# A change to a kernel

A Trainium2 kernel in raw Bass. Each change is traced through the code before it is run; then its result is given, and at the end why.

## The inputs

From the reference program:

~~~python
D_MODEL = 1024
BATCH = 1
SEQ = 256
DEPTH = 1
CHUNK = 64
HEAD_DIM = 64
N_HEADS_SB = 4
N_HEADS_CH = 8
CONV_CH = 256
CONV_WIDTH = 3
N_PREV_CHUNKS = 8
BAND = (N_PREV_CHUNKS + 1) * CHUNK
REL_CLIP = 128
Q_BLOCK = 128
D_SB = N_HEADS_SB * HEAD_DIM
D_CH = N_HEADS_CH * HEAD_DIM
D_MIX = D_SB + D_CH + CONV_CH
D_IN = 3 * D_SB + 3 * D_CH + 3 * CONV_CH
N_OUT_GROUPS = D_MIX // HEAD_DIM
D_FF = ((8 * D_MODEL // 3 + 255) // 256) * 256
EPS = 1e-6
GMLP_WIDTH = 768
GMLP_GROUPS = 4
GMLP_GROUP_DIM = GMLP_WIDTH // GMLP_GROUPS
GMLP_CHUNK = 128
HEADS_PER_GROUP = 4
DILATED_GROUPS = ((128, 1), (512, 4), (2048, 16))
N_ATTN_GROUPS = 3
N_ATTN_HEADS = N_ATTN_GROUPS * HEADS_PER_GROUP
ATTN_WIDTH = N_ATTN_HEADS * HEAD_DIM
ATTN_OUT_WIDTH = HEADS_PER_GROUP * HEAD_DIM
ATTN_BLOCK = 128
ROPE_THETA = 500000.0
ROT_DIM = HEAD_DIM // 4
N_BRANCHES = 2
IN_WIDTH = 2 * GMLP_WIDTH + 3 * ATTN_WIDTH + N_BRANCHES * D_MODEL
D_FF_2 = 2816
_drawn_inputs = setup_inputs
def setup_inputs(seed=0):
    out = dict(first_inputs(seed))
    for name, value in second_inputs(seed + 1).items():
        if name != "x":
            out[name + "_2"] = value
    return out
def setup_inputs(seed=0):
    import zlib
    import numpy as np
    out = dict(_drawn_inputs(seed))
    spreads = {}
    factors = {'q_norm_w': 4.219,
     'k_norm_w': 5.337,
     'out_norm_w': 3.388,
     'ffn_norm_w': 4.665,
     'mix_norm_g_2': 7.198,
     'gmlp_norm_g_2': 27.676,
     'ffn_norm_g_2': 16.537,
     'conv_b_2': 47.222,
     'final_norm_g_2': 8.111,
     'b_spatial_2': 3.419}
    for name, (base, spread) in spreads.items():
        noise = np.random.default_rng([zlib.crc32(name.encode()), seed]).standard_normal(out[name].shape)
        drawn = base * np.exp(spread * noise) if base else spread * noise
        out[name] = __import__('jax').numpy.asarray(drawn.astype(out[name].dtype))
    for name, factor in factors.items():
        out[name] = (out[name] * factor).astype(out[name].dtype)
    return out
~~~

## The kernel

This version passes the check below. Parts that the changes do not touch are left out, as marked.

~~~python
import concourse.bass as bass
from concourse import mybir
import numpy as np
F32 = mybir.dt.float32
F32R = mybir.dt.float32r
I32 = mybir.dt.int32
ALU = mybir.AluOpType
ACT = mybir.ActivationFunctionType
AX = mybir.AxisListType
D = 1024
FF = 2816
NF = FF // 128
KT = D // 128
EPS = 1e-6
BIG = 1.0e30
HOLD = 4
WARM = 10
UNIT = 1024
GROUPS_1 = [(0, 512), (512, 256), (768, 512), (1280, 512), (1792, 512)]
CONV_COLS = [2560, 2816, 2688, 2944, 2304, 2432]
GROUPS_2 = [(1536, 512), (2048, 256), (2304, 512), (2816, 256), (3072, 512), (3584, 256),
            (768, 512), (1280, 256)]
GATES_AHEAD = 2
GATE_COLS = 3840
V_AN, V_ON, V_QK, V_CW, V_GG, V_C2, V_CB, V_N = 0, 8, 16, 18, 24, 30, 96, 118
MAGIC = 1.5 * 2.0 ** 23
TWO_PI = 6.283185307179586
TP_HI = round(TWO_PI * 1024) / 1024
TP_LO = TWO_PI - TP_HI
PI_32 = 3.1415925
INV_FREQ = [1.0, 0.1939227432012558, 0.03760603070259094, 0.007292664609849453, 0.0014142135623842478,
            0.00027424818836152554, 5.3182957344688475e-05, 1.0313385246263351e-05]
TURNS = {8: -1.6105975943630455, 16: 2.3772461169130457, 24: -0.8939688666801969}
def split_angle(v):
    hi = round(TURNS[v] * 1024) / 1024
    return hi, TURNS[v] - hi
def ffn_steps():
    steps = [("up", 0)]
    for f in range(NF):
        steps.append(("gu" if f >= 4 else "g", f))
        if 0 <= f - 2 < NF - HOLD:
            steps.append(("dn", f - 2))
    return steps + [("dn", f) for f in range(NF - HOLD, NF)]
def merge_steps():
    steps = [("gate", d) for d in range(GATES_AHEAD)]
    for d in range(KT):
        if d + GATES_AHEAD < KT:
            steps.append(("gate", d + GATES_AHEAD))
        steps.append(("br", d))
        if 0 <= d - HOLD:
            steps.append(("out", d - HOLD))
    return steps + [("out", d) for d in range(KT - HOLD, KT)]
def weight_units():
    units = []
    def tiles(name, c0):
        units.append([(name, k, c0, 128) for k in range(KT)])
    def groups(name, cols):
        for c0, w in cols:
            per = UNIT // w
            for k in range(0, KT, per):
                units.append([(name, k + i, c0, w) for i in range(per)])
    def ffn(gate, up, up0, down):
        for what, f in ffn_steps():
            if what == "up":
                groups(up, [(up0, 512)])
            elif what == "dn":
                units.append([(down, f, 0, D)])
            else:
                tiles(gate, f * 128)
                if what == "gu":
                    tiles(up, up0 + f * 128)
# ... lines 72 to 91 left out
class Queue:
    def __init__(self, sem):
        self.sem, self.count, self.ops, self.seen = sem, 0, [], {}
    def wait(self, *tokens):
        for sem, value in tokens:
            if self.seen.get(sem.name, 0) < value:
                self.seen[sem.name] = value
                self.ops.append((None, sem, value))
    def __call__(self, fn, *tokens, inc=True):
        self.wait(*tokens)
        self.ops.append([fn, inc])
        if inc:
            self.count += 1
            return (self.sem, self.count)
    def mark(self):
        if not self.ops[-1][1]:
            self.ops[-1][1] = True
            self.count += 1
        return (self.sem, self.count)
    def dma(self, sem, value, fn, *tokens):
        self.wait(*tokens)
        self.ops.append((fn, sem))
        return (sem, value)
    def play(self, eng):
        for op in self.ops:
            if op[0] is None:
                eng.wait_ge(op[1], op[2])
            elif op[1] is True:
                op[0](eng).then_inc(self.sem, 1)
            elif op[1] is False:
                op[0](eng)
            else:
                op[0](eng).then_inc(op[1], 16)
def two_block_program(nc, T, out):
    units = weight_units()
    NU = len(units)
    NR, NH, LA = 4, 7, 5
    def at(off, name, shape, dt=F32):
        return nc.alloc_sbuf_tensor_at(name, shape, dt, offset=off)
    class Arena:
        def __init__(self, lo, hi=229360):
            self.lo, self.hi = lo, hi
        def __call__(self, name, shape, dt=F32):
            off, n = self.lo, 4
            for s in shape[1:]:
                n *= s
            self.lo = off + (n + 31) // 32 * 32
            assert self.lo <= self.hi, (name, self.lo, self.hi)
            return at(off, name, shape, dt)
    M = Arena(16512)
# ... lines 142 to 145 left out
    xa_at = M.lo
    xa_h = M("xa_h", [128, KT, 256], F32R)
    xa_l = M("xa_l", [128, KT, 256], F32R)
    xb_at = M.lo
    xb_h = M("xb_h", [128, KT, 256], F32R)
# ... lines 151 to 168 left out
    pb = [nc.alloc_psum_tensor(f"bank{i}", [128, 512], F32) for i in range(8)]
    def semaphore(name):
        return nc.alloc_semaphore(f"s_{name}")
    sraw = [semaphore(f"raw{i}") for i in range(NR)]
    P, A, V, G = [Queue(semaphore(n)) for n in ("pe", "act", "dve", "pool")]
    S = Queue(None)
    def mm(o, l, r, start, stop, *w, inc=False):
        return P(lambda e: e.matmul(o, l, r, start=start, stop=stop), *w, inc=inc)
    def mm3(o, lh, ll, rh, rl, first, last, *w):
        mm(o, lh, rh, first, False, *w)
        mm(o, lh, rl, False, False)
        mm(o, ll, rh, False, last)
    def tr(o, i):
        P(lambda e: e.transpose(o, i, ident[:, :]), id_tok, inc=False)
    def act(o, i, f, *w, **kw):
        return A(lambda e: e.activation(o, i, f, **kw), *w)
    def copy(o, i, *w, **kw):
        return act(o, i, ACT.Copy, *w, **kw)
    def vcopy(o, i, *w):
        return V(lambda e: e.tensor_copy(o, i), *w)
    def tt(q, o, a, b, op, *w):
        return q(lambda e: e.tensor_tensor(out=o, in0=a, in1=b, op=op), *w)
    def ts(q, o, a, s1, s2, op0, op1, *w):
        if op1 is None:
            return q(lambda e: e.tensor_scalar(o, a, s1, None, op0=op0), *w)
        return q(lambda e: e.tensor_scalar(o, a, s1, s2, op0=op0, op1=op1), *w)
    def stt(o, a, s, b, op0, op1, *w):
        return V(lambda e: e.scalar_tensor_tensor(out=o, in0=a, scalar=s, in1=b, op0=op0, op1=op1), *w)
    def rsum(o, i, *w):
        return V(lambda e: e.tensor_reduce(o, i, AX.X, ALU.add), *w)
    def low(o, src, hi, *w):
        return tt(V, o, src, hi.bitcast(F32), ALU.subtract, *w)
    def low_gain(o, src, gain, hi, *w):
        return stt(o, src, gain, hi.bitcast(F32), ALU.mult, ALU.subtract, *w)
    def memset(o, v, *w):
        return G(lambda e: e.memset(o, v), *w)
    def select(o, pattern, op, fill, base, cm, *w):
        return G(lambda e: e.affine_select(out=o, in_=o, compare_op=op, fill=fill, base=base,
                                           pattern=pattern, channel_multiplier=cm), *w)
    def inv_sqrt(o, i, n, *w):
        return tt(G, o, i, half[:, 0:n], ALU.pow, half_tok, *w)
    def flat(ap):
        return ap.rearrange("p a b -> p (a b)")
    def by64(ap):
        return ap.rearrange("p (g d) -> p g d", d=64)
    def over64(ap):
        return ap.unsqueeze(2).broadcast_to([128, ap.shape[1], 64])
    weights = {"split": 0, "load": 0, "unit": 0, "hold": False}
    raw_tok, whi_tok, wlo_tok, wfree = {}, {}, {}, {}
    loads = [0] * NR
    def load_to(c):
        while weights["load"] <= min(c, NU // 2 - 1):
            n = weights["load"]
            slot = raw[n % NR]
            split_before = [wlo_tok[2 * (n - NR) + 1]] if n >= NR else []
            loads[n % NR] += 1
            tok = S.dma(sraw[n % NR], 16 * loads[n % NR],
                        lambda e, n=n, slot=slot: e.dma_start(slot[:, :], T["w"][n]), *split_before)
            raw_tok[2 * n], raw_tok[2 * n + 1] = tok, tok
            weights["load"] += 1
    def load_halves(u):
        c = u // 2
        for i in range(2):
            o = slice(u % 2 * UNIT + i * 512, u % 2 * UNIT + i * 512 + 512)
            raw_tok[u, i] = S.dma(semaphore(f"first{u}{i}"), 16,
                                  lambda e, o=o: e.dma_start(raw[c][:, o], T["w"][c][:, o]))
        weights["load"] = c + 1
    def load_unit(u):
        c, o = u // 2, slice(u % 2 * UNIT, u % 2 * UNIT + UNIT)
        raw_tok[u] = S.dma(semaphore(f"first{u}"), 16, lambda e: e.dma_start(raw[c][:, o], T["w"][c][:, o]))
        weights["load"] = c + 1
    def split_half(u, i):
        o = slice(i * 512, i * 512 + 512)
        src = raw[u // 2][:, u % 2 * UNIT + i * 512:u % 2 * UNIT + i * 512 + 512]
        h, l = whi[u][:, o], wlo[u][:, o]
        whi_tok[u, i] = copy(h, src, raw_tok[u, i])
        wlo_tok[u, i] = wlo_tok[u] = low(l, src, h, whi_tok[u, i])
        weights["split"] = u + 1
    def split_to(u):
        while weights["split"] <= min(u, NU - 1) and not weights["hold"]:
            n = weights["split"]
            if n >= NH and n - NH not in wfree:
                return
            c = n // 2
# ... lines 253 to 260 left out
    def next_units(n):
        weights["unit"] += n
        return list(range(weights["unit"] - n, weights["unit"]))
    def unit(u):
        split_to(u + LA)
        P.wait(wlo_tok[u])
        return whi[u % NH], wlo[u % NH]
    def release(u):
        wfree[u] = P.mark()
        return wfree[u]
    bank_free = {i: [] for i in range(8)}
    def token_unit(u, ts_, xh, xl, banks, ready):
        h, l = unit(u)
        w = units[u][0][3]
        for t in ts_:
            for i, (_, k, _, _) in enumerate(units[u]):
                first = bank_free[banks[t]] if k == 0 else []
                mm3(pb[banks[t]][:, 0:w], xh[:, k, t * 128:t * 128 + 128], xl[:, k, t * 128:t * 128 + 128],
                    h[:, i * w:(i + 1) * w], l[:, i * w:(i + 1) * w], k == 0, k == KT - 1, *first, *ready(k, t))
    def feature_unit(u, bank, c0, t0, t1, xh, xl, ready):
        h, l = unit(u)
        for k in range(KT):
            first = bank_free[bank] if k == 0 else []
            mm3(pb[bank][:, c0:c0 + t1 - t0], h[:, k * 128:k * 128 + 128], l[:, k * 128:k * 128 + 128],
                xh[:, k, t0:t1], xl[:, k, t0:t1], k == 0, k == KT - 1, *first, *ready(k))
    acc_tok = {}
    def out_unit(u, ts_, lh, ll, first, last, *w, halves=(0, 1)):
        h, l = unit(u)
        for t in ts_:
            for hf in halves:
                bank = 4 + 2 * t + hf
                mm3(pb[bank][:, :], lh[:, t * 128:t * 128 + 128], ll[:, t * 128:t * 128 + 128],
                    h[:, hf * 512:hf * 512 + 512], l[:, hf * 512:hf * 512 + 512], first, last,
                    *(bank_free[bank] if first else []), *w)
                if last:
                    acc_tok[t, hf] = P.mark()
    gain_tok, norm_tok = {}, {"x": [], "xn0": [], "xn1": [], "dst": []}
    ld_row = [semaphore(f"row{i}") for i in range(2)]
    rows = [0, 0]
    def load_gain(slot, name, *w):
        rows[slot] += 1
        gain_tok[name] = S.dma(ld_row[slot], 16 * rows[slot], lambda e: e.dma_start(
            gains[slot][:, :], T[name].broadcast_to([128, D])), *w)
    def add_norm(t, slot, name, to):
# ... lines 305 to 315 left out
        for hf in range(2):
            c = slice(hf * 512, hf * 512 + 512)
            norm_tok[t, hf] = stt(to[:, c], xres[:, t, c], rstd[:, t:t + 1], gains[slot][:, c], ALU.mult, ALU.mult,
                                  g, gain_tok[name])
    def norm_transposes(t, dh, dl):
        for hf in range(2):
            bank = 2 + hf
            P.wait(norm_tok[t, hf], *bank_free[bank])
            for i in range(4):
                c = hf * 512 + i * 128
# ... lines 326 to 367 left out
    ld = {n: semaphore(n) for n in ("vec", "x", "bias", "ws", "bb", "pos")}
    vec_tok = S.dma(ld["vec"], 16, lambda e: e.dma_start(vec[:, :], T["vec"]))
    xt_tok = []
    for k in range(0, KT, 2):
        tok = S.dma(semaphore(f"xt{k}"), 16, lambda e, k=k: e.dma_start(xt[:, k:k + 2, :], T["xt"][:, k:k + 2, :]))
# ... lines 373 to 380 left out
    N = Arena(phase)
# ... lines 382 to 392 left out
    bias = N("bias", [128, 8, 256])
# ... lines 394 to 404 left out
    den = N("den", [128, 16])
# ... lines 406 to 418 left out
    qkg_tok = ts(G, qkg[:, :], qkg[:, :], -0.125, None, ALU.mult, None, g)
    P.wait(one_tok)
    for _ in range(WARM):
        mm(pb[6][:, 0:128], ones[:, :], ones[:, :], True, True)
# ... lines 423 to 429 left out
    def first_group(w, banks):
        for k in range(KT):
            u, o = k // 2, slice(k % 2 * 512, k % 2 * 512 + 512)
            h, l = whi[u][:, o], wlo[u][:, o]
            parts = ((xa_h, h, (xhi_tok[k], whi_tok[u, k % 2])), (xa_l, h, (xtok[k],)), (xa_h, l, (wlo_tok[u, k % 2],)))
            for i, (x, m, toks) in enumerate(parts):
                for t in range(2):
                    mm(pb[banks[t]][:, :], x[:, k, t * 128:t * 128 + 128], m, k == 0 and i == 0, k == KT - 1 and i == 2, *toks)
            if k % 2 == 1:
                release(u)
                split_to(LA)
# ... lines 441 to 445 left out
    def rms_1():
        P.wait(sq_tok, one_tok)
        for t in range(2):
            mm(pb[7][:, t:t + 1], xsq[:, 0, t * 128:t * 128 + 128], ones[:, 0:1], True, True)
        v = ts(V, mean[:, 0:2], pb[7][:, 0:2], 1.0 / D, EPS, ALU.mult, ALU.add, P.mark())
        bank_free[7] = [v]
        return inv_sqrt(rstd[:, 0:2], mean[:, 0:2], 2, v)
    sb = {}
    def sb_transposes():
        P.wait(*sb["qk"])
        for half_, bank in ((0, 4), (1, 5)):
            for b in range(2):
# ... lines 458 to 467 left out
    def sb_score(h):
        b, p0, bank = h // 2, 64 * (h % 2), 4 + h % 2
        zm, sp, _, _ = wk[4 * (h % 2):4 * (h % 2) + 4]
        used_before = sb.get(("out", h - 2), [])
        q, k = qta[p0:p0 + 64, b, :], kta[p0:p0 + 64, b, :]
        mm(pb[bank][:, 0:256], k[:, 0:128], q, True, True, sb["qT"], sb["kT"], *bank_free[bank])
        p = mm(pb[bank][:, 256:384], k[:, 128:256], q[:, 128:256], True, True, inc=True)
        v = tt(V, zm[:, :], pb[bank][:, 0:384], flat(sbmask[:, :, :]), ALU.add, p, sbm_tok, *used_before)
        bank_free[bank] = [v]
        a = act(sp[:, :], zm[:, :], ACT.Abs, v)
        a = act(sp[:, :], sp[:, :], ACT.Exp, a, scale=-1.0)
        sb["sp", h] = act(sp[:, :], sp[:, :], ACT.Ln, a, bias=1.0)
    def sb_logs(h):
        zm, sp, L, gm = wk[4 * (h % 2):4 * (h % 2) + 4]
        sb["L", h] = stt(L[:, :], zm[:, :], 0.0, sp[:, :], ALU.max, ALU.add, sb["sp", h])
        sb["g", h] = stt(gm[:, :], zm[:, :], 0.0, sp[:, :], ALU.min, ALU.subtract)
    def sb_after(h):
        _, _, L, gm = wk[4 * (h % 2):4 * (h % 2) + 4]
        mm(pb[6][:, 0:256], tri[:, :], L[:, 0:256], True, False, sb["L", h], tri_tok, neg_tok, *bank_free[6])
        mm(pb[6][:, 128:256], negs[:, :], L[:, 256:384], False, True)
        p = mm(pb[6][:, 256:384], tri[:, :], L[:, 256:384], True, True, inc=True)
        v = tt(V, gm[:, :], pb[6][:, 0:384], gm[:, :], ALU.add, p, sb["g", h])
        bank_free[6] = [v]
        sb["w", h] = act(gm[:, :], gm[:, :], ACT.Exp, v)
    def sb_out(h):
        gm = wk[4 * (h % 2) + 3]
        c = slice(h * 64, h * 64 + 64)
        o0, o1 = pb[7][:, h * 64:h * 64 + 64], pb[7][:, 256 + h * 64:256 + h * 64 + 64]
        mm(o0, gm[:, 0:128], va[:, 0, c], True, True, sb["w", h], *sb["v"], *bank_free[7])
        mm(o1, gm[:, 128:256], va[:, 0, c], True, False)
        sb["out", h] = [mm(o1, gm[:, 256:384], va[:, 1, c], False, True, inc=True)]
    finishes = [0]
    sq_free, ytok = {0: [], 1: []}, {}
    def finish(bank, kt, ptok, den_col=None, den_tok=None):
        n = finishes[0]
        finishes[0] += 1
# ... lines 504 to 514 left out
        def scaled():
            v.append(tt(V, by64(y[:, :]), by64(src), over64(r8), ALU.mult, g, stok))
        def transposed():
            P.wait(*v)
            for b in range(2):
                for t in range(2):
                    c, i = b * 256 + t * 128, t * 256 + b * 128
                    tr(pb[bank][:, c:c + 128], y[:, i:i + 128])
            p = P.mark()
            gn = [vec[:, V_ON + kt + b:V_ON + kt + b + 1] for b in range(2)]
            for b in range(2):
                a = copy(xb_h[:, kt + b, :], pb[bank][:, b * 256:b * 256 + 256], p, scale=gn[b])
            for b in range(2):
                ytok[kt + b] = low_gain(xb_l[:, kt + b, :], pb[bank][:, b * 256:b * 256 + 256], gn[b],
                                        xb_h[:, kt + b, :], a)
            bank_free[bank] = [ytok[kt + 1]]
        return scaled, transposed
    ch = {}
    def head_norm(x, toks, n):
        m, r = hst[:, n, 0, :], hst[:, n, 1, :]
        for t in range(2):
            s2 = sq[t]
            a = act(s2[:, :], x[:, t, :], ACT.Square, toks[t], *sq_free[t], scale=0.125)
            v = rsum(m[:, 8 * t:8 * t + 8], by64(s2[:, :]), a)
            sq_free[t] = [v]
        g = ts(G, m, m, EPS, None, ALU.add, None, v)
        g = inv_sqrt(r, m, 16, g)
        return lambda: [tt(V, by64(x[:, t, :]), by64(x[:, t, :]), over64(r[:, 8 * t:8 * t + 8]), ALU.mult, g)
                        for t in range(2)]
    def ch_transposes(src, dst, toks, what):
        P.wait(*toks)
        for hf in range(2):
            bank = 4 + hf
            P.wait(*bank_free[bank])
            for b in range(2):
                for t in range(2):
# ... lines 551 to 560 left out
        b, p0, bank, s = h // 2, 64 * (h % 2), 4 + h % 2, wk[h % 4]
        used_before = ch["T", h - 4] if h >= 4 else sb["out", 2] + sb["out", 3]
# ... lines 563 to 565 left out
        for c0, c1, m0, t in ((0, 256, 0, 1), (256, 384, 128, 0)):
# ... lines 567 to 572 left out
        bank_free[bank] = [v]
    def ch_probs(h):
        bank, s, pt = 6 + h % 2, wk[h % 4], wk[4 + h % 4]
        used_before = ch["out", h - 4] if h >= 4 else sb["out", 2] + sb["out", 3]
        P.wait(ch["e", h], *bank_free[bank])
        for i in range(3):
            tr(pb[bank][:, i * 128:i * 128 + 128], s[:, i * 128:i * 128 + 128])
        p = P.mark()
        ch["T", h] = [p]
        ch["pT", h] = copy(pt[:, :], pb[bank][:, 0:384], p, *used_before)
        bank_free[bank] = [ch["pT", h]]
    def ch_out(h):
        bank, pt, c, o = 2 + h // 4, wk[4 + h % 4], slice(h * 64, h * 64 + 64), (h % 4) * 64
        o0, o1 = pb[bank][:, o:o + 64], pb[bank][:, 256 + o:256 + o + 64]
        mm(o1, pt[:, 0:128], vb[:, 0, c], True, False, ch["pT", h], *ch["v"], *bank_free[bank])
        mm(o1, pt[:, 128:256], vb[:, 1, c], False, True)
        ch["out", h] = [mm(o0, pt[:, 256:384], vb[:, 0, c], True, True, inc=True)]
    def ch_finish(g):
        v = V(lambda e: e.reciprocal(rden[:, g * 8:g * 8 + 8], den[:, g * 8:g * 8 + 8]), ch["e", 4 * g + 3])
        return finish(2 + g, 2 + 2 * g, ch["out", 4 * g + 3][0], 8 * g, v)
    cv = {}
    def conv_unit(n):
        bank, c0, ft, u = [0, 0, 1, 1, 0, 0][n], 256 * (n % 2), n // 2, next_units(1)[0]
# ... lines 596 to 607 left out
        elif n in (4, 5):
# ... lines 609 to 615 left out
    def rstd_rows():
        v = [ts(V, dgr[:, t, :], ident[:, :], rstd[:, t:t + 1], None, ALU.mult, None, id_tok, *rstd_tok)
             for t in range(2)]
        def rows():
            P.wait(*v, one_tok, *bank_free[7])
            for t in range(2):
                mm(pb[7][:, t * 128:t * 128 + 128], ones[:, :], dgr[:, t, :], True, True)
            a = copy(rbc[:, :], pb[7][:, 0:256], P.mark())
            bank_free[7] = [a]
            cv["r2bc"] = act(r2bc[:, :], rbc[:, :], ACT.Square, a)
        return rows
# ... lines 627 to 662 left out
    def sb_step(n):
        if 0 <= n - 2 < 4:
            sb_out(n - 2)
        if 0 <= n - 1 < 4:
            sb_after(n - 1)
        if n < 4:
            sb_score(n)
            sb_logs(n)
# ... lines 671 to 732 left out
    def mix_1(k):
        return us[k], xb_h[:, k, :], xb_l[:, k, :], [ytok[k]]
    for k in range(KT - HOLD):
# ... lines 736 to 740 left out
        elif k == 1:
            P.wait(cv["out"], *bank_free[1])
            for t in range(2):
                for ft in range(2):
# ... lines 745 to 753 left out
    def ffn(xh, xl, activation, slot, name, dst, between=lambda f: None):
# ... lines 755 to 762 left out
        done, htok, utok = {}, {}, []
        def gated(f, p):
            g, x, h, l, bank = ga[f % 2], hx[f % 2], hh[f % 6][:, :], hl[f % 6][:, :], (f + 2) % 4
            a = activation(f, g, bank, p)
            u = uf[:, f, :] if f < 4 else pb[bank][:, 256:512]
            v = tt(V, x[:, :], u, g[:, :], ALU.mult, a, *(utok if f < 4 else []))
            bank_free[bank] = [v]
            a = copy(h, x[:, :], v, *([done[f - 6]] if f >= 6 else []))
            htok[f] = low(l, x[:, :], h, a)
            between(f)
        def down(f):
            return hh[f % 6], hl[f % 6], [htok[f]]
        def ready(k, t=1):
            return [norm_tok["T", t, k // 4]]
        def up_transposes():
            for i in range(2):
                P.wait(*xtoks, *bank_free[i])
                for f in range(2):
                    for t in range(2):
                        c = f * 256 + t * 128
                        tr(pb[i][:, c:c + 128], ux[t][:, (2 * i + f) * 128:(2 * i + f) * 128 + 128])
                utok.append(copy(flat(uf[:, 2 * i:2 * i + 2, :]), pb[i][:, :], P.mark()))
                bank_free[i] = [utok[i]]
# ... lines 786 to 812 left out
    def silu(f, g, bank, p):
        return act(g[:, :], pb[bank][:, 0:256], ACT.Silu, p)
    C = Arena(phase + 24 * 1024)
    ws = C("ws", [128, 4, 128])
    bb = C("bb", [128, 6, 128])
    dmask = C("dmask", [128, 3, 256])
# ... lines 819 to 824 left out
    load_gain(0, "ffn_norm_g_2")
    G.wait(*after_mix)
    ws_tok = select(ws[:, :, :], [[0, 4], [1, 128]], ALU.is_ge, 0.0, 0, -1, ws_ld)
    g = G(lambda e: e.iota(dist_i[:, :], [[-1, 256]], base=128, channel_multiplier=1))
# ... lines 829 to 837 left out
    dmask_tok = select(dmask[:, 0, :], [[1, 256]], ALU.is_ge, BIG, 0, -1, g)
    pos_tok = S.dma(ld["pos"], 16, lambda e: e.dma_start(pos_i[:, :], T["pos"]))
    r_, c_, h1, h0, m1, m0, big, small, n_, x_ = [ang[:, i, :] for i in range(10)]
    posf = ang[:, 10, 0:2]
    def step(o, a, s1, s2, op0, op1=None, *w):
        return ts(G, o, a, s1, s2, op0, op1, *w, (G.sem, G.count))
    def plus(o, a, b, op=ALU.add):
        return tt(G, o, a, b, op, (G.sem, G.count))
    def nearest(o, a, scale):
        step(o, a, scale, MAGIC, ALU.mult, ALU.add)
        step(o, o, MAGIC, None, ALU.subtract)
    def take(o, a, n, c):
        step(x_, n, -c, None, ALU.mult)
        plus(o, a, x_)
# ... lines 852 to 861 left out
    parts = ((m1, 8), (h0, 16), (h1, 24))
    step(big, m1, 0.0, None, ALU.mult)
    step(small, m1, 0.0, None, ALU.mult)
    for b, v in parts:
        hi, lo = split_angle(v)
# ... lines 867 to 870 left out
    take(small, small, n_, TP_LO)
    nearest(n_, m0, 1.0 / TWO_PI)
    take(m0, m0, n_, TP_HI)
    take(m0, m0, n_, TP_LO)
    plus(big, big, small)
    plus(r_, big, m0)
    nearest(n_, r_, 1.0 / TWO_PI)
    take(r_, r_, n_, TP_HI)
    take(r_, r_, n_, TP_LO)
    step(r_, r_, PI_32, -PI_32, ALU.min, ALU.max)
    step(c_, r_, 0.0, None, ALU.max)
    step(x_, r_, 0.0, None, ALU.min)
    plus(c_, x_, c_, ALU.subtract)
    ang_tok = [step(c_, c_, TWO_PI / 4, None, ALU.add)]
    def sines(f):
        if f == 12:
            a = act(rope[:, :, 0, :].rearrange("p t i -> p i t"), ang[:, 1, :].rearrange("p (i t) -> p i t", t=2),
                    ACT.Sin, *ang_tok)
            rope_tok.append(a)
            a = act(rope[:, :, 1, :].rearrange("p t i -> p i t"), ang[:, 0, :].rearrange("p (i t) -> p i t", t=2),
                    ACT.Sin)
            rope_tok.append(a)
    rope_tok = []
    ffn(xa_h, xa_l, silu, 1, "mix_norm_g_2", (xb_h, xb_l), sines)
    load_gain(1, "final_norm_g_2", norm_tok[1, 0], norm_tok[1, 1])
    qtok = at(xa_at, "qtok", [128, 2, 768])
    ktok = at(xa_at + 6144, "ktok", [128, 2, 768])
    N = Arena(C.lo)
    qt = N("qt", [128, 6, 256])
    kt = N("kt", [128, 6, 256])
    sc = [N(f"sc{i}", [128, 768]) for i in range(2)]
    pt = [N(f"pt{i}", [128, 768]) for i in range(2)]
    K = Arena(C.lo)
    sg = [K(f"sg{i}", [128, 512]) for i in range(4)]
    mt = K("mt", [128, 512])
    mx = [K(f"mx{i}", [128, 256]) for i in range(2)]
    mh = [K(f"mh{i}", [128, 256], F32R) for i in range(6)]
    ml = [K(f"ml{i}", [128, 256], F32R) for i in range(6)]
    N.lo = max(N.lo, K.lo)
    N2 = Arena(phase, phase + 24 * 1024)
    vtok = N2("vtok", [128, 2, 768])
    zv = N2("zv", [128, 2, 768])
    rtmp = N2("rtmp", [128, 4, 96])
    uT = N2("uT", [128, 6, 256])
    yb = N2("yb", [128, 2, 256])
    yy = [N(f"yy{i}", [128, 512]) for i in range(2)]
    dmin = N("dmin", [128, 16])
    dden = N("dden", [128, 8])
    drec = N("drec", [128, 8])
    vst = N("vst", [128, 6])
    ready_x = lambda k, t: [norm_tok["T", t, k // 4]]
    done = {}
    def group_2(i, dst, c0, func=ACT.Copy):
        w = GROUPS_2[i][1]
        banks = (2 * i % 3, (2 * i + 1) % 3)
        us = next_units(w // 128)
        if i == 0:
            for n, u in enumerate(us):
                if n == 3:
                    norm_transposes(1, xb_h, xb_l)
                token_unit(u, (0,), xb_h, xb_l, banks, ready_x)
        for u in us:
            token_unit(u, (1,) if i == 0 else (0, 1), xb_h, xb_l, banks, ready_x)
            p = release(u)
            if u == us[-1]:
                done[i] = []
                for t in range(2):
                    a = act(dst[:, t, c0:c0 + w], pb[banks[t]][:, 0:w], func, p)
                    bank_free[banks[t]] = [a]
                    done[i].append(a)
            yield
    def rotate(x, toks):
        r = []
        for t in range(2):
            x3 = by64(x[:, t, :])
            x1, x2 = x3[:, :, 0:8], x3[:, :, 8:16]
            cos, sin = [rope[:, t, j, :].unsqueeze(1).broadcast_to([128, 12, 8]) for j in range(2)]
            m = [rtmp[:, j, :].rearrange("p (h d) -> p h d", d=8) for j in range(4)]
            for j, (a, b) in enumerate(((x1, cos), (x2, sin), (x1, sin), (x2, cos))):
                g = tt(G, m[j], a, b, ALU.mult, *toks, *rope_tok, *r)
            tt(G, x1, m[0], m[1], ALU.subtract, g)
            g = tt(G, x2, m[2], m[3], ALU.add)
            r = [g]
        return r
    def qk_transposes(src, dst, b, bank, toks, scale):
        P.wait(*toks, *bank_free[bank])
        for i in range(2):
            for t in range(2):
                tr(pb[bank][:, i * 256 + t * 128:i * 256 + t * 128 + 128], src[:, t, (b + i) * 128:(b + i) * 128 + 128])
        p = P.mark()
        if scale is not None:
            r = copy(flat(dst[:, b:b + 2, :]), pb[bank][:, :], p, scale=scale)
        else:
            r = vcopy(flat(dst[:, b:b + 2, :]), pb[bank][:, :], p)
        bank_free[bank] = [r]
        return r
    STEPS = [(j, t) for j in range(4) for t in (1, 0)]
    dl = {}
    def dl_score(n):
        j, t = STEPS[n]
        s, w = sc[n % 2], 256 if t else 128
        used_before = dl.get(("T", n - 2), [])
        for g in range(3):
            blk, p0 = (4 * g + j) // 2, 64 * (j % 2)
            bank, c = (4 + g // 2, 256 * (g % 2)) if t else (5, 128 * g)
            p = mm(pb[bank][:, c:c + w], qt[p0:p0 + 64, blk, t * 128:t * 128 + 128], kt[p0:p0 + 64, blk, 0:w],
                   True, True, *qT_tok, *kT_tok, *(bank_free[bank] if c == 0 else []), inc=True)
        m0, m1 = dmin[:, 2 * n:2 * n + 1], dmin[:, 2 * n + 1:2 * n + 2]
        def least(o, i, mask, start, res, *w):
            return V(lambda e: e.tensor_tensor_reduce(o, i, mask, 1.0, start, ALU.add, ALU.min, res), *w)
        if t:
            v = least(s[:, 0:512], pb[4][:, :], flat(dmask[:, 0:2, :]), BIG, m0, p, dmask_tok, *used_before)
            bank_free[4] = [v]
            v = least(s[:, 512:768], pb[5][:, 0:256], dmask[:, 2, :], m0, m1, v)
        else:
            v = least(s[:, 0:384].rearrange("p (g k) -> p g k", g=3),
                      pb[5][:, 0:384].rearrange("p (g k) -> p g k", g=3), dmask[:, :, 128:256], BIG, m1,
                      p, dmask_tok, *used_before)
        bank_free[5] = [v]
        dl["e", n] = act(s[:, 0:3 * w], s[:, 0:3 * w], ACT.Exp, v, bias=m1, scale=-1.0,
                         accum_out=dden[:, t * 4 + j:t * 4 + j + 1])
    def dl_probs(n):
        j, t = STEPS[n]
        s, o = sc[n % 2], pt[n % 2]
        used_before = dl.get(("out", n - 2), [])
        nb = 6 if t else 3
        P.wait(dl["e", n])
        for bank, b0, b1 in ((6, 0, min(nb, 4)), (7, 4, nb)):
            if b0 >= b1:
                continue
            P.wait(*bank_free[bank])
            for b in range(b0, b1):
                tr(pb[bank][:, (b - b0) * 128:(b - b0) * 128 + 128], s[:, b * 128:b * 128 + 128])
            p = P.mark()
            d, i = o[:, b0 * 128:b1 * 128], pb[bank][:, 0:(b1 - b0) * 128]
            r = copy(d, i, p, *used_before) if bank == 6 else vcopy(d, i, p, *used_before)
            bank_free[bank] = [r]
            dl["pT", n, bank] = r
        dl["T", n] = [p]
    def dl_out(n):
        j, t = STEPS[n]
        o, kts = pb[3][:, t * 256 + j * 64:t * 256 + j * 64 + 64], 2 if t else 1
        for g in range(3):
            for k in range(kts):
                b = g * kts + k
                c = (4 * g + j) * 64
                mm(o, pt[n % 2][:, b * 128:b * 128 + 128], vtok[:, k, c:c + 64], b == 0, b == 3 * kts - 1,
                   dl["pT", n, 6 if b < 4 else 7], *done[4], *done[5], *(bank_free[3] if n == 0 else []))
        dl["out", n] = [P.mark()]
    def dl_finish():
        v = V(lambda e: e.reciprocal(drec[:, :], dden[:, :]), dl["e", 7])
        v = tt(V, by64(flat(yb[:, :, :])), by64(pb[3][:, :]), over64(drec[:, :]), ALU.mult, dl["out", 7][0], v)
        def transposed():
            P.wait(v)
            for b in range(2):
                for t in range(2):
                    tr(pb[3][:, b * 256 + t * 128:b * 256 + t * 128 + 128], yb[:, t, b * 128:b * 128 + 128])
            o = flat(xa_h[:, 6:8, :])
            a = copy(o, pb[3][:, :], P.mark())
            branch_tok.append(low(flat(xa_l[:, 6:8, :]), pb[3][:, :], o, a))
            bank_free[3] = [branch_tok[-1]]
        return transposed
    branch_tok = []
    def v_norm():
        for t in range(2):
            junk = flat(uT[:, 3 * t:3 * t + 3, :])
            junk_tok.append(act(junk, zv[:, t, :], ACT.Square, *done[6], *done[7], scale=768.0 ** -0.5,
                            accum_out=vst[:, t:t + 1]))
        g = ts(G, vst[:, 2:4], vst[:, 0:2], EPS, None, ALU.add, None, *junk_tok)
        g = inv_sqrt(vst[:, 4:6], vst[:, 2:4], 2, g)
        return [ts(V, zv[:, t, :], zv[:, t, :], vst[:, 4 + t:5 + t], None, ALU.mult, None, g) for t in range(2)]
    mixed_tok, junk_tok = {}, []
    def token_mix(i, toks):
        bank = 4 + i
        P.wait(ws_tok, *toks, *bank_free[bank])
        for c in (2 * i, 2 * i + 1):
            for t in range(2):
                o = (c % 2) * 256 + t * 128
                ga, gb = c * 128 // 192, (c * 128 + 64) // 192
                if ga == gb:
                    mm(pb[bank][:, o:o + 128], zv[:, t, c * 128:c * 128 + 128], ws[:, ga, :], True, True)
                else:
                    mm(pb[bank][0:64, o:o + 128], zv[:, t, c * 128:c * 128 + 64], ws[:, ga, :], True, True)
                    mm(pb[bank][64:128, o:o + 128], zv[:, t, c * 128 + 64:c * 128 + 128], ws[:, gb, :], True, True)
        mixed_tok[i] = P.mark()
    def token_gate(i):
        bank, y = 4 + i, yy[i % 2]
        for c in (2 * i, 2 * i + 1):
            o = (c % 2) * 256
            v = stt(y[:, o:o + 256].rearrange("p (t s) -> p t s", t=2),
                    pb[bank][:, o:o + 256].rearrange("p (t s) -> p t s", t=2), vec[:, V_GG + c:V_GG + c + 1],
                    bb[:, c, :].unsqueeze(1).broadcast_to([128, 2, 128]), ALU.mult, ALU.add, mixed_tok[i], bb_tok, *gate_old[i % 2])
        bank_free[bank] = [v]
        v = tt(V, y[:, :], y[:, :], flat(uT[:, 2 * i:2 * i + 2, :]), ALU.mult, v, u_tok[i])
        o = flat(xa_h[:, 2 * i:2 * i + 2, :])
        a = copy(o, y[:, :], v)
        gate_old[i % 2] = [a]
        branch_tok.append(low(flat(xa_l[:, 2 * i:2 * i + 2, :]), y[:, :], o, a))
    gate_old = {0: [], 1: []}
    u_tok = {}
    def u_unit(c):
        bank = (c // 2) % 3
        u = next_units(1)[0]
        if c % 2 == 1:
            bank_free[bank] = []
        feature_unit(u, bank, 256 * (c % 2), 0, 256, xb_h, xb_l, lambda k: ready_x(k, 0) + ready_x(k, 1))
        p = release(u)
        if c % 2 == 1:
            u_tok[c // 2] = act(flat(uT[:, c - 1:c + 1, :]), pb[bank][:, :], ACT.Gelu, p, *junk_tok)
            bank_free[bank] = [u_tok[c // 2]]
    for i, (dst, c0) in enumerate(((qtok, 0), (qtok, 512))):
        for _ in group_2(i, dst, c0):
            pass
    qr = rotate(qtok, done[0] + done[1])
    for n, _ in enumerate(group_2(2, ktok, 0)):
        if n == 2:
            qT_tok = [qk_transposes(qtok, qt, 0, 4, qr, -0.125), qk_transposes(qtok, qt, 2, 5, qr, -0.125)]
        elif n == 3:
            qT_tok.append(qk_transposes(qtok, qt, 4, 6, qr, -0.125))
    for _ in group_2(3, ktok, 512):
        pass
    kr = rotate(ktok, done[2] + done[3])
    for n, _ in enumerate(group_2(4, vtok, 0)):
        if n == 2:
            kT_tok = [qk_transposes(ktok, kt, 2 * i, b, kr, None) for i, b in enumerate((7, 4, 5))]
        elif n == 3:
            dl_score(0)
    for n, _ in enumerate(group_2(5, vtok, 512)):
        dl_score(1 + n)
        dl_probs(n)
    for n, _ in enumerate(group_2(6, zv, 0, ACT.Gelu)):
        dl_score(3 + n)
        dl_out(n)
        dl_probs(2 + n)
    for n, _ in enumerate(group_2(7, zv, 512, ACT.Gelu)):
        if n == 0:
            dl_score(7)
        dl_out(4 + n)
        dl_probs(6 + n)
    vn = v_norm()
    u_unit(0)
    dl_out(6)
    u_unit(1)
    dl_out(7)
    attended = dl_finish()
    u_unit(2)
    token_mix(0, vn)
    attended()
    u_unit(3)
    token_mix(1, vn)
    token_gate(0)
    u_unit(4)
    token_mix(2, vn)
    u_unit(5)
    token_gate(1)
    token_gate(2)
    held = []
    sg_tok, m_tok, sum_tok = {}, {}, {}
    def merge_gate(d):
        bank = d % 2
        for b, u in enumerate(next_units(2)):
            if b == 1:
                bank_free[bank] = []
            feature_unit(u, bank, 256 * b, 0, 256, xb_h, xb_l, lambda k: [])
            p = release(u)
        sg_tok[d] = act(sg[d % 4][:, :], pb[bank][:, :], ACT.Sigmoid, p, *sum_tok.get(d - 4, []))
        bank_free[bank] = [sg_tok[d]]
    def merge(d):
        bank, u = 2 + d % 2, next_units(1)[0]
        h, l = unit(u)
        P.wait(*branch_tok, *bank_free[bank])
        for k in range(KT):
            c = 0 if k < 6 else 256
            mm3(pb[bank][:, c:c + 256], h[:, k * 128:k * 128 + 128], l[:, k * 128:k * 128 + 128],
                xa_h[:, k, :], xa_l[:, k, :], k in (0, 6), k in (5, 7))
        p = release(u)
        v = tt(V, mt[:, :], pb[bank][:, :], sg[d % 4][:, :], ALU.mult, p, sg_tok[d])
        bank_free[bank] = [v]
        x, h, l = mx[d % 2], mh[d % 6][:, :], ml[d % 6][:, :]
        v = tt(V, x[:, :], mt[:, 0:256], mt[:, 256:512], ALU.add, v)
        sum_tok[d] = [v]
        a = copy(h, x[:, :], v, *out_done.get(d - 6, []))
        m_tok[d] = low(l, x[:, :], h, a)
    out_done = {}
    for what, d in merge_steps():
        if what == "gate":
            merge_gate(d)
        elif what == "br":
            merge(d)
        else:
# ... lines 1161 to 1164 left out
            else:
                held.append((u, mh[d % 6], ml[d % 6], [m_tok[d]]))
    held_out(held, 0, "ffn_norm_g_2", (xb_h, xb_l))
    def conv_gelu(f, g, bank, p):
        w = [vec[:, V_C2 + 3 * f + j:V_C2 + 3 * f + j + 1] for j in range(3)]
        a = act(g[:, :], pb[bank][:, 0:256], ACT.Identity, p, scale=w[2], bias=vec[:, V_CB + f:V_CB + f + 1])
        v = stt(g[:, 1:256], pb[bank][:, 0:255], w[1], g[:, 1:256], ALU.mult, ALU.add, a)
        v = stt(g[:, 2:256], pb[bank][:, 0:254], w[0], g[:, 2:256], ALU.mult, ALU.add, v)
        return act(g[:, :], g[:, :], ACT.Gelu, v)
    ffn(xb_h, xb_l, conv_gelu, 1, "final_norm_g_2", None)
    ends = []
    for t in range(2):
        for hf in range(2):
            c = slice(hf * 512, hf * 512 + 512)
            s = semaphore(f"out{t}{hf}")
            src = (xn if t == 0 else last)[:, c]
            ends.append(S.dma(s, 16, lambda e, src=src, t=t, c=c: e.dma_start(out[:, t, c], src), norm_tok[t, hf]))
    S.wait(*ends)
    play(nc, S, P, A, V, G)
def play(nc, S, P, A, V, G):
    with nc.Block() as block:
        @block.sync
        def _(e):
            S.play(e)
        @block.tensor
        def _(e):
            P.play(e)
        @block.scalar
        def _(e):
            A.play(e)
        @block.vector
        def _(e):
            V.play(e)
        @block.gpsimd
        def _(e):
            G.play(e)
def host_layout(I):
    def tiles(v):
        return v.reshape(-1, 128).T
# ... lines 1204 to 1216 left out
    qk = np.stack([np.tile(I[n][0], 2) for n in ("q_norm_w", "k_norm_w")], axis=1)
# ... lines 1218 to 1233 left out
def kernel(**inputs):
# ... lines 1235 to 1239 left out
    for n, a in laid.items():
        a = np.ascontiguousarray(a)
        arrays[f"in_{n}_dram"] = a
        args[n] = nc.dram_tensor(f"in_{n}_dram", a.shape, mybir.dt.from_np(a.dtype), kind="ExternalInput").ap()
    out = nc.dram_tensor("out_0_dram", (128, 2, D), F32, kind="ExternalOutput").ap()
# ... lines 1245 to 1248 left out
~~~

## The check

Each version is built for the chip and then run in the instruction-level simulator with its race detector on. The run must end, and the outputs must be finite and agree with the reference within bounds. A version can fail by a data race, a semaphore race, a deadlock, NaN or inf, wrong values, a read of memory that it has not written, or a refusal by the build. The simulator fills memory that was never written with NaN and refuses most reads of bytes that still belong to an earlier tile.

## Change 1, to the kernel above

~~~diff
--- before.py
+++ after.py
@@ -912,7 +912,6 @@
     zv = N2("zv", [128, 2, 768])
     rtmp = N2("rtmp", [128, 4, 96])
     uT = N2("uT", [128, 6, 256])
-    yb = N2("yb", [128, 2, 256])
     yy = [N(f"yy{i}", [128, 512]) for i in range(2)]
     dmin = N("dmin", [128, 16])
     dden = N("dden", [128, 8])
@@ -964,72 +963,74 @@
             r = vcopy(flat(dst[:, b:b + 2, :]), pb[bank][:, :], p)
         bank_free[bank] = [r]
         return r
-    STEPS = [(j, t) for j in range(4) for t in (1, 0)]
+    STEPS = [(p, t) for p in range(2) for t in (1, 0)]
     dl = {}
-    def dl_score(n):
-        j, t = STEPS[n]
-        s, w = sc[n % 2], 256 if t else 128
-        used_before = dl.get(("T", n - 2), [])
+    def dl_scores(m):
+        p, t = STEPS[m]
+        w = 256 if t else 128
+        scored = {}
         for g in range(3):
-            blk, p0 = (4 * g + j) // 2, 64 * (j % 2)
-            bank, c = (4 + g // 2, 256 * (g % 2)) if t else (5, 128 * g)
-            p = mm(pb[bank][:, c:c + w], qt[p0:p0 + 64, blk, t * 128:t * 128 + 128], kt[p0:p0 + 64, blk, 0:w],
-                   True, True, *qT_tok, *kT_tok, *(bank_free[bank] if c == 0 else []), inc=True)
-        m0, m1 = dmin[:, 2 * n:2 * n + 1], dmin[:, 2 * n + 1:2 * n + 2]
-        def least(o, i, mask, start, res, *w):
-            return V(lambda e: e.tensor_tensor_reduce(o, i, mask, 1.0, start, ALU.add, ALU.min, res), *w)
-        if t:
-            v = least(s[:, 0:512], pb[4][:, :], flat(dmask[:, 0:2, :]), BIG, m0, p, dmask_tok, *used_before)
-            bank_free[4] = [v]
-            v = least(s[:, 512:768], pb[5][:, 0:256], dmask[:, 2, :], m0, m1, v)
-        else:
-            v = least(s[:, 0:384].rearrange("p (g k) -> p g k", g=3),
-                      pb[5][:, 0:384].rearrange("p (g k) -> p g k", g=3), dmask[:, :, 128:256], BIG, m1,
-                      p, dmask_tok, *used_before)
-        bank_free[5] = [v]
-        dl["e", n] = act(s[:, 0:3 * w], s[:, 0:3 * w], ACT.Exp, v, bias=m1, scale=-1.0,
-                         accum_out=dden[:, t * 4 + j:t * 4 + j + 1])
-    def dl_probs(n):
-        j, t = STEPS[n]
-        s, o = sc[n % 2], pt[n % 2]
-        used_before = dl.get(("out", n - 2), [])
+            for i in range(2):
+                r = slice(64 * i, 64 * i + 64)
+                bank, c = (4 + 2 * i + g // 2, 256 * (g % 2)) if t else (5 + 2 * i, 128 * g)
+                scored[i] = mm(pb[bank][:, c:c + w], qt[r, 2 * g + p, t * 128:t * 128 + 128], kt[r, 2 * g + p, 0:w],
+                               True, True, *qT_tok, *kT_tok, *(bank_free[bank] if c == 0 else []), inc=g == 2)
+        for i in range(2):
+            s, b0, b1, n = sc[i], 4 + 2 * i, 5 + 2 * i, 2 * m + i
+            m0, m1 = dmin[:, 2 * n:2 * n + 1], dmin[:, 2 * n + 1:2 * n + 2]
+            den, inv = dden[:, n:n + 1], drec[:, n:n + 1]
+            turned = dl.get(("T", m - 1, i), [])
+            def least(o, i, mask, start, res, *w):
+                return V(lambda e: e.tensor_tensor_reduce(o, i, mask, 1.0, start, ALU.add, ALU.min, res), *w)
+            if t:
+                v = least(s[:, 0:512], pb[b0][:, :], flat(dmask[:, 0:2, :]), BIG, m0, scored[i], dmask_tok, *turned)
+                bank_free[b0] = [v]
+                v = least(s[:, 512:768], pb[b1][:, 0:256], dmask[:, 2, :], m0, m1, v)
+            else:
+                v = least(s[:, 0:384].rearrange("p (g k) -> p g k", g=3),
+                          pb[b1][:, 0:384].rearrange("p (g k) -> p g k", g=3), dmask[:, :, 128:256], BIG, m1,
+                          scored[i], dmask_tok, *turned)
+            bank_free[b1] = [v]
+            a = act(s[:, 0:3 * w], s[:, 0:3 * w], ACT.Exp, v, bias=m1, scale=-1.0, accum_out=den)
+            dl["e", m, i] = (a, den, inv)
+        for i in range(2):
+            a, den, inv = dl["e", m, i]
+            v = V(lambda e: e.reciprocal(inv, den), a)
+            dl["p", m, i] = ts(V, sc[i][:, 0:3 * w], sc[i][:, 0:3 * w], inv, None, ALU.mult, None, v)
+    def dl_probs(m):
+        t = STEPS[m][1]
         nb = 6 if t else 3
-        P.wait(dl["e", n])
-        for bank, b0, b1 in ((6, 0, min(nb, 4)), (7, 4, nb)):
-            if b0 >= b1:
-                continue
-            P.wait(*bank_free[bank])
-            for b in range(b0, b1):
-                tr(pb[bank][:, (b - b0) * 128:(b - b0) * 128 + 128], s[:, b * 128:b * 128 + 128])
-            p = P.mark()
-            d, i = o[:, b0 * 128:b1 * 128], pb[bank][:, 0:(b1 - b0) * 128]
-            r = copy(d, i, p, *used_before) if bank == 6 else vcopy(d, i, p, *used_before)
-            bank_free[bank] = [r]
-            dl["pT", n, bank] = r
-        dl["T", n] = [p]
-    def dl_out(n):
-        j, t = STEPS[n]
-        o, kts = pb[3][:, t * 256 + j * 64:t * 256 + j * 64 + 64], 2 if t else 1
+        for i in range(2):
+            P.wait(dl["p", m, i])
+            for bank, b0, b1 in ((4 + 2 * i, 0, min(nb, 4)), (5 + 2 * i, 4, nb)):
+                if b0 >= b1:
+                    continue
+                P.wait(*bank_free[bank])
+                for b in range(b0, b1):
+                    tr(pb[bank][:, (b - b0) * 128:(b - b0) * 128 + 128], sc[i][:, b * 128:b * 128 + 128])
+                p = P.mark()
+                d, o = pt[i][:, b0 * 128:b1 * 128], pb[bank][:, 0:(b1 - b0) * 128]
+                r = (copy if b0 == 0 and (t or i == 0) else vcopy)(d, o, p, *dl.get(("out", m - 1), []))
+                bank_free[bank] = [r]
+                dl["pT", m, i, b0] = r
+            dl["T", m, i] = [p]
+    def dl_out(m):
+        p, t = STEPS[m]
+        kts = 2 if t else 1
         for g in range(3):
             for k in range(kts):
                 b = g * kts + k
-                c = (4 * g + j) * 64
-                mm(o, pt[n % 2][:, b * 128:b * 128 + 128], vtok[:, k, c:c + 64], b == 0, b == 3 * kts - 1,
-                   dl["pT", n, 6 if b < 4 else 7], *done[4], *done[5], *(bank_free[3] if n == 0 else []))
-        dl["out", n] = [P.mark()]
+                for i in range(2):
+                    c = (4 * g + 2 * p + i) * 64
+                    mm(pb[3][64 * i:64 * i + 64, p * 256 + t * 128:p * 256 + t * 128 + 128], vtok[:, k, c:c + 64],
+                       pt[i][:, b * 128:b * 128 + 128], b == 0, b == 3 * kts - 1, dl["pT", m, i, 0 if b < 4 else 4],
+                       *done[4], *done[5], *(bank_free[3] if m == 0 else []))
+        dl["out", m] = [P.mark()]
     def dl_finish():
-        v = V(lambda e: e.reciprocal(drec[:, :], dden[:, :]), dl["e", 7])
-        v = tt(V, by64(flat(yb[:, :, :])), by64(pb[3][:, :]), over64(drec[:, :]), ALU.mult, dl["out", 7][0], v)
-        def transposed():
-            P.wait(v)
-            for b in range(2):
-                for t in range(2):
-                    tr(pb[3][:, b * 256 + t * 128:b * 256 + t * 128 + 128], yb[:, t, b * 128:b * 128 + 128])
-            o = flat(xa_h[:, 6:8, :])
-            a = copy(o, pb[3][:, :], P.mark())
-            branch_tok.append(low(flat(xa_l[:, 6:8, :]), pb[3][:, :], o, a))
-            bank_free[3] = [branch_tok[-1]]
-        return transposed
+        o = flat(xa_h[:, 6:8, :])
+        a = copy(o, pb[3][:, :], *dl["out", 3])
+        branch_tok.append(low(flat(xa_l[:, 6:8, :]), pb[3][:, :], o, a))
+        bank_free[3] = [branch_tok[-1]]
     branch_tok = []
     def v_norm():
         for t in range(2):
@@ -1094,29 +1095,33 @@
         if n == 2:
             kT_tok = [qk_transposes(ktok, kt, 2 * i, b, kr, None) for i, b in enumerate((7, 4, 5))]
         elif n == 3:
-            dl_score(0)
+            dl_scores(0)
     for n, _ in enumerate(group_2(5, vtok, 512)):
-        dl_score(1 + n)
-        dl_probs(n)
+        if n == 1:
+            dl_probs(0)
     for n, _ in enumerate(group_2(6, zv, 0, ACT.Gelu)):
-        dl_score(3 + n)
-        dl_out(n)
-        dl_probs(2 + n)
+        if n == 0:
+            dl_out(0)
+            dl_scores(1)
+        elif n == 2:
+            dl_probs(1)
+        elif n == 3:
+            dl_out(1)
+            dl_scores(2)
     for n, _ in enumerate(group_2(7, zv, 512, ACT.Gelu)):
-        if n == 0:
-            dl_score(7)
-        dl_out(4 + n)
-        dl_probs(6 + n)
+        if n == 1:
+            dl_probs(2)
     vn = v_norm()
     u_unit(0)
-    dl_out(6)
+    dl_out(2)
+    dl_scores(3)
     u_unit(1)
-    dl_out(7)
-    attended = dl_finish()
     u_unit(2)
+    dl_probs(3)
     token_mix(0, vn)
-    attended()
     u_unit(3)
+    dl_out(3)
+    dl_finish()
     token_mix(1, vn)
     token_gate(0)
     u_unit(4)
~~~

### Trace

1. Diff hunk by hunk.
- Hunk 1 removes `yb` from arena N2. Nothing in N2 follows it.
- Hunk 2 makes STEPS four (p, t) entries. `dl_scores(m)` scores a head pair: banks 4,5 for i=0 and 6,7 for i=1, buffers `sc[i]`, columns n=2m+i of `dden` and `drec`, with normalisation moved ahead of the transposes.
- `dl_probs(m)` transposes `sc[i]` into `pt[i]` through banks 4..7. `dl_out(m)` writes bank 3 with features on partitions. `dl_finish` copies bank 3 straight to `xa_h`/`xa_l`.
- Hunk 3 changes the schedule inside groups 4 to 7 and the u_unit sequence.

2. Removal of `yb`. Its only users were the old `dl_finish` and `transposed`, both removed. The caller `attended()` is gone too. No name dangles.

3. Head indexing in `dl_scores`. The old block was `(4 * g + j) // 2` with rows `64 * (j % 2)`. With j=2p+i this is 2g+p and rows 64i, which the new lines use. For m=0 (p=0, t=1), g=0 takes block 0, g=1 block 2, g=2 block 4; for p=1 they are 1, 3, 5. All are within `qt`'s six blocks.

4. Banks of the scores. For t=1, i=0: g=0 bank 4 col 0, g=1 bank 4 col 256, g=2 bank 5 col 0. For i=1: banks 6 and 7. For t=0: bank 5 or 7 at columns 0, 128, 256. Each bank's first matmul has c == 0 and waits on `bank_free`. The two row tiles (rows 0-63 and 64-127) never share a bank, so the row-tile collision of the Trainium skill's PSUM page does not arise. `inc=g == 2` gives a token for each i; matmuls complete in program order, so `scored[0]` covers g=0 and g=1 of i=0.

5. `least` in a loop: does deferral hurt it? `Queue.__call__` only stores: `self.ops.append([fn, inc])`; `play` later runs `op[0](eng)`. So any lambda sees the values its free names have at play time. In `least` the lambda's names o, i, mask, start, res are parameters of that one call, so each call has its own cells. `act`, `ts` and `mm` likewise bind by parameter. These are safe.

6. The new reciprocal, same question:
`a, den, inv = dl["e", m, i]`
`v = V(lambda e: e.reciprocal(inv, den), a)`
Here `inv` and `den` are locals of `dl_scores`, not parameters of an inner call, and there is no default such as `e, n=n`, which `load_to` does use. Trip i=0 assigns `dden[:, 2m]` and `drec[:, 2m]` and stores the lambda. Trip i=1 reassigns both to column 2m+1 and stores another lambda. Both lambdas share the same two cells, and `dl_scores` returns with column 2m+1 in them. `play` runs after the whole program has been recorded.

7. Emitted operations for m=0. Vector queue: least(i=0) twice, least(i=1) twice, wait a0, reciprocal `drec[:,1] <- dden[:,1]`, wait v, scale `sc[0]` by `drec[:,0]`, wait a1, reciprocal `drec[:,1] <- dden[:,1]`, wait, scale `sc[1]` by `drec[:,1]`. The scale does hold `drec[:,0]`, since `ts` receives `inv` as an argument at record time. Scalar queue: wait least(0), Exp into `sc[0]` with accum to `dden[:,0]` (a0), wait least(1), Exp into `sc[1]` with accum to `dden[:,1]` (a1).

8. What orders the first reciprocal against the Exp of i=1? The reciprocal reads `dden[:,1]`, which that Exp writes on ScalarE. The reciprocal's wait is `a` of trip 0, that is a0; a1 comes one later on the same semaphore. The Exp of i=1 waits only for least(1), which is before the reciprocal on the Vector queue. So neither precedes the other by any wait: an unordered read and write across engines. It repeats at m=1 (column 3), m=2 (column 5), m=3 (column 7). Least(1) takes about as long as Exp(0), so Exp(1) is likely in flight as the reciprocal issues.

9. Second consequence: who writes `drec[:,0]`? The old full-width reciprocal in `dl_finish` is gone, and both new ones write column 1. Columns 0, 2, 4, 6 of `drec` are never written under that name, yet the scale of `sc[0]` reads them. The bytes are NaN fill or leftovers of an earlier phase at the same offset; the arena sizes there are partly left out, so which cannot be told. Head i=0 is wrong either way.

10. Remaining places. `dl_probs`: for t=1, i=0 uses banks 4 (four blocks) and 5 (two); i=1 banks 6 and 7; for t=0 banks 4 and 6 with three blocks. Each waits `bank_free`. `pt[i]` waits `("out", m-1)`, recorded already: out(0) precedes probs(1), out(1) precedes probs(2), out(2) precedes probs(3).

11. `dl_out`: outputs at partitions 64i, columns p*256+t*128. The i=0 and i=1 groups are interleaved in bank 3 but lie in quadrants 0-1 and 2-3, so one start flag does not clear the other's bits. Later groups' starts clear bits only, after earlier groups are finished. Feature row 64i+d in block p matches `xa_h[:, 6 + p]`. `dl_finish` waits `dl["out", 3]`, and PE order covers m=0..2.

12. Schedule: `dl_probs(3)` uses banks 4 and 6 before `token_mix(0)` on bank 4 and `token_mix(2)` on bank 6, which wait `bank_free`. Group loops have four trips for width 512 and two for 256, so every call is reached.

13. Weighing. The layout is sound, but the late-bound reciprocal is certain on every schedule. Its first symptom is at the first reciprocal of m=0: an access of `dden[:,1]` that nothing orders with ScalarE's accumulator write. The read of unwritten `drec[:,0]` follows one Vector instruction later, and NaN or wrong values would come after that. A data race is forecast first, with an unwritten read or NaN as the rival report.

Verdict before the run: it fails with a data race (chance of passing: 3 in 100).

### Result

The version read memory that it had not written, or went out of bounds.

~~~text
RuntimeError: Attempt to read data for sbuf tensor dden_185 (id: 142) accessed memory that's potentially conflicting with
  - sq1_122 (line 130, 
~~~

## Trying a fix

Trace steps 6 to 8 found it: the first stored reciprocal reads `dden[:, 1]`, ordered only behind the Exp of column 0. The message names `dden_185`, whose bytes are still those of the earlier tensor `sq1_122`; 130 belongs to that tensor's entry, where the text is cut. The lambda must bind both columns when recorded.

~~~diff
--- before.py
+++ after.py
@@ -996,5 +996,5 @@
         for i in range(2):
             a, den, inv = dl["e", m, i]
-            v = V(lambda e: e.reciprocal(inv, den), a)
+            v = V(lambda e, inv=inv, den=den: e.reciprocal(inv, den), a)
             dl["p", m, i] = ts(V, sc[i][:, 0:3 * w], sc[i][:, 0:3 * w], inv, None, ALU.mult, None, v)
     def dl_probs(m):
~~~

Each reciprocal now reads the column that its own awaited Exp wrote and fills the column that its scale reads, so columns 0, 2, 4 and 6 of `drec` get written. No space, wait or count changes. The remaining risk is a fault hidden behind this one: the interleaved groups in bank 3, or `drec` written earlier over left-out tensors. Bank waits, feature rows and buffer reuse hold when recounted, so a pass is likely. Chance of passing: 88 in 100.

The patched version passed the check.

The pass confirms that binding both columns at record time cures the fault: each reciprocal follows the Exp that wrote its input and fills the column that its scale reads. No wait is added and no overlap or part of the change is given up. The printed hunks show no other lambda to mend. The forecast's doubts over bank 3 and `drec` met no failure in this check; the patched version was not run on a chip.

## Why change 1 failed

Python looks up a stored lambda's free names when `play` calls it, not when `Queue` appends it, while the wait and the operand of `ts` are fixed at record time. Before the change, `dl_finish` held a single reciprocal over all of `drec` and `dden`, with no name that a loop rebinds, behind `dl["e", 7]`.

By the code a chip would be harmed too (not run): even columns of `drec` are scaled by but never written, and the Trainium skill's architecture page says engines synchronise only through semaphores.

The trace in hindsight. The cause was reached in steps 6 to 8; the forecast of the report went wrong in step 13. Step 8 treated `dden[:,1]` only as an unordered read and write, although it said that the i=1 Exp was "likely in flight". It did not ask who had written that column before. The printed code answers: `accum_out=den` of the i=1 Exp is its sole writer, and trip 0's wait does not cover it. The column was therefore first used by a read that could find the bytes of an earlier tile, which the stated check refuses.

Step 9 asked this very question of `drec[:,0]`, and step 13 then placed the unwritten read "one Vector instruction later". That place is right for `drec[:,0]`, but the first unwritten read is the first reciprocal's own, of `dden[:,1]`. That the race report would come ahead of that refusal was assumed, not shown.

Step 9's second fault is real in the failing code, but the message does not report it.

To carry over. When a change adds a lambda inside a loop to a queue that is played later, check that each operand whose name the loop rebinds is bound per call, by a parameter or default. If it is not, take the last trip's operand and ask whether the wait kept from the earlier trip covers that operand's first write, and whether anything still writes the earlier trips' outputs.
